# A change to a kernel

A Trainium2 kernel in raw Bass. Each change is traced through the code before it is run; then its result is given, and at the end why.

## The inputs

From the reference program:

~~~python
D_MODEL = 1024
BATCH = 1
SEQ = 512
DEPTH = 1
DEC_BATCH = 8
DEC_SEQ = 4
PAST_LEN = 4096
PAGE_SIZE = 128
MLA_HEADS = 8
QK_NOPE_DIM = 64
QK_ROPE_DIM = 32
V_HEAD_DIM = 64
Q_LORA_RANK = 384
KV_LORA_RANK = 256
KV_CACHE_DIM = KV_LORA_RANK + QK_ROPE_DIM
ROPE_THETA = 10000.0
MLA_SCALE = (QK_NOPE_DIM + QK_ROPE_DIM) ** -0.5
Q_BLOCK = 128
LRU_WIDTH = D_MODEL // 2
LRU_BLOCKS = 8
LRU_BLOCK_DIM = LRU_WIDTH // LRU_BLOCKS
LRU_C = 8.0
CONV_WIDTH = 4
MIX_OUT = MLA_HEADS * V_HEAD_DIM + LRU_WIDTH
IN_PROJ_DIM = Q_LORA_RANK + KV_LORA_RANK + QK_ROPE_DIM + 2 * LRU_WIDTH
IN_SPLITS = (Q_LORA_RANK, Q_LORA_RANK + KV_LORA_RANK, Q_LORA_RANK + KV_LORA_RANK + QK_ROPE_DIM,
             Q_LORA_RANK + KV_LORA_RANK + QK_ROPE_DIM + LRU_WIDTH)
N_MEM = 256
MEM_HEADS = 4
MEM_HEAD_DIM = D_MODEL // MEM_HEADS
D_FF = 4 * D_MODEL
EPS = 1e-6
F32 = jnp.float32
kernel_name = "hybrid_mla_rglru_memory_decode_step"
~~~

The reference program's inputs, by name, type and shape:

~~~text
x_prompt: float32 [1, 512, 1024]
x_sample: float32 [8, 4, 1024]
cache_mla: float32 [1, 320, 128, 288]
cache_mem_k: float32 [1, 8, 256, 4, 256]
cache_mem_v: float32 [1, 8, 256, 4, 256]
state_lru_h: float32 [1, 8, 512]
state_conv: float32 [1, 8, 3, 512]
page_table: int32 [8, 32]
mem_prompt: float32 [1, 256, 1024]
norm_mix_g: float32 [1, 1024]
w_in: float32 [1, 1024, 1696]
q_norm_g: float32 [1, 384]
w_q_up: float32 [1, 384, 768]
kv_norm_g: float32 [1, 256]
w_uk: float32 [1, 256, 8, 64]
w_uv: float32 [1, 256, 8, 64]
conv_w: float32 [1, 4, 512]
conv_b: float32 [1, 512]
lru_w_a: float32 [1, 8, 64, 64]
lru_b_a: float32 [1, 512]
lru_w_x: float32 [1, 8, 64, 64]
lru_b_x: float32 [1, 512]
lru_lambda: float32 [1, 512]
w_out: float32 [1, 1024, 1024]
norm_mem_g: float32 [1, 1024]
mem_norm_g: float32 [1, 1024]
w_mem_q: float32 [1, 1024, 1024]
w_mem_k: float32 [1, 1024, 1024]
w_mem_v: float32 [1, 1024, 1024]
w_mem_o: float32 [1, 1024, 1024]
norm_mlp_g: float32 [1, 1024]
w_up: float32 [1, 1024, 4096]
w_down: float32 [1, 4096, 1024]
final_norm_g: float32 [1024]
~~~

## The kernel

This version passes the check below. Parts that the changes do not touch are left out, as marked.

~~~python
import concourse.bass as bass
from concourse import mybir
from contextlib import ExitStack
F32 = mybir.dt.float32
F32R = mybir.dt.float32r
I32 = mybir.dt.int32
U32 = mybir.dt.uint32
ALU = mybir.AluOpType
ACT = mybir.ActivationFunctionType
AX = mybir.AxisListType.X
D, TP, BD, TD = 1024, 512, 8, 4
TS = BD * TD
T = TP + TS
HALF = T // 2
KD = D // 128
# ... lines 16 to 42 left out
T_OUT, T_MQ, T_MO, T_MLP = 44, 52, 60, 68
# ... lines 44 to 50 left out
BANK_OF = (0, 2, 3, 0, 1, 3, 2)
# ... lines 52 to 63 left out
def build(nc, x_prompt, x_sample, cache_mla, cache_mem_k, cache_mem_v, state_lru_h, state_conv, page_table,
# ... lines 65 to 71 left out
    with ctx:
# ... lines 73 to 76 left out
        def at(name, shape, dt, offset):
            return nc.alloc_sbuf_tensor_at(name, shape, dt, offset=offset)
# ... lines 79 to 102 left out
        act_hi = keep("act_hi", [128, KD, T], F32R)
        act_lo = keep("act_lo", [128, KD, T], F32R)
# ... lines 105 to 123 left out
        M0 = P0 + 36864
# ... lines 125 to 172 left out
        nmn = at("nmn", [128, 2], F32, M0 + 37344)
        pTs = at("pTs", [128, 512], F32, M0 + 37440)
        qrc = at("qrc", [128, BD * 32], F32, M0 + 50112)
        ctxn = at("ctxn", [128, 512], F32, M0 + 41792)
        qlat = at("qlat", [128, 2, BD, 32], F32, M0 + 43968)
        qropez = at("qropez", [128, BD, 128], F32, M0 + 46016)
        ps = [at("ps0", [128, 512], F32, M0 + 50112), at("ps1", [128, 512], F32, R0)]
        pick = at("pick", [128, 32], F32, M0 + 52160)
        wuv = at("wuv", [128, 2, 512], F32, COS0)
        ctxh = at("ctxh", [128, NH, CR], F32, Q0)
        pnT = at("pnT", [32, 256], F32, Q0 + 16384)
        ml = at("ml", [32, 2, 9, BD], F32, M0 + 18432)
        wt = at("wt", [32, 9, BD], F32, M0 + 19072)
        mx = at("mx", [32, BD], F32, M0 + 19456)
        wq = at("wq", [128, 18], F32, M0 + 19520)
        wd = at("wd", [128, 16, 32], F32, M0 + 19648)
        fin = at("fin", [128, 2, CR], F32, M0 + 21760)
        ctxa = at("ctxa", [128, 2, BD, 32], F32, M0 + 23808)
        mp = at("mp", [128, 2, M], F32, M0)
        mpT = at("mpT", [128, 2, 2, 512], F32, M0 + 2048)
        kcT = at("kcT", [128, 8, 4, 128], F32, M0)
        kv = [at(f"kv{i}", [128, 2, D], F32, o) for i, o in enumerate(
            [P0 + 8192 * i for i in range(4)] + [M0 + 16384 + 8192 * i for i in range(3)])]
        kv7 = [at(f"kv7{m}", [128, D], F32, o) for m, o in enumerate((P0 + 32768, R0))]
        zq = at("zq", [128, 8, 288], F32, M0 + 40960)
        sps = at("sps", [128, 256], F32, M0 + 50176)
        sctx = at("sctx", [128, 256], F32, M0 + 51200)
        msm = at("msm", [128, 3, 16], F32, M0 + 52224)
        sst = at("sst", [128, 4], F32, M0 + 52416)
        qm = at("qm", [128, KD, T], F32, Q0)
# ... lines 203 to 209 stand in the diff
        b12 = at("b12", [128, 4, HALF], F32, M0 + 43520)
        r1 = at("r1", [128, 4, HALF], F32, M0 + 47872)
        pw_hi = at("pw_hi", [128, 7, 512], F32R, S0)
        pw_lo = at("pw_lo", [128, 7, 512], F32R, S0 + 14336)
        rx_lo = at("rx_lo", [128, 4, 3 * HALF], F32R, S0 + 28672)
        rx = at("rx", [128, 3 * HALF], F32, S0 + 41728)
        praw = [at(f"praw{z}", [128, 2, 2, 512], F32, o) for z, o in enumerate((Q0, S0 + 44992))]
        rx_hi = at("rx_hi", [128, 4, 3 * HALF], F32R, Q0 + 8192)
        yn = at("yn", [128, 5, D], F32, P0)
        gps = ctx.enter_context(nc.psum_tensor("gps", [128, 4, 512], F32))
        aux = ctx.enter_context(nc.psum_tensor("aux", [128, 4, 512], F32))
        ident_in, const_in, vec_in, side_in = sem("ident_in"), sem("const_in"), sem("vec_in"), sem("side_in")
        x_in = [sem(f"x_in{i}") for i in range(5)]
        mem_in = sem("mem_in")
        raw_in = [sem(f"raw_in{i}") for i in range(2)]
        raw_rest = [sem(f"raw_rest{i}") for i in range(2)]
        w_ready, pool_step, w_half, w_hi = sem("w_ready"), sem("pool_step"), sem("w_half"), sem("w_hi")
        tile_done = sem("tile_done")
        tile_free = [sem("tile_free0"), sem("tile_free1")]
        dve_step, act_step = sem("dve_step"), sem("act_step")
        pool_set = sem("pool_set")
        side_T, vec_ok = sem("side_T"), sem("vec_ok")
        xt_T, xt_a, xt_d = sem("xt_T"), sem("xt_a"), sem("xt_d")
        nm_sqa, nm_sum, nm_used, nm_var, nm_rs, nm_t, nm_hi, nm_lo = (
            sem(f"nm_{s}") for s in ("sqa", "sum", "used", "var", "rs", "t", "hi", "lo"))
        nx_hi, nx_lo, nx_sq, nx_acc, nx_ps, nx_var, nx_rt = (
            sem(f"nx_{s}") for s in ("hi", "lo", "sq", "acc", "ps", "var", "rt"))
        mn_a, mn_d, mn_hi, mn_lo = (sem(f"mn_{s}") for s in ("a", "d", "hi", "lo"))
        kr_ok = sem("kr_ok")
        mem_half, mem_T, mem_ev, mem_out = sem("mem_half"), sem("mem_T"), sem("mem_ev"), [sem("mem_out0"), sem("mem_out1")]
        xc_ok, lg_ps, lg_e, lg_r, lg_a, lg_v, lg_s, lg_u = (
            sem(f"lru_{s}") for s in ("conv", "gates", "exp", "sig", "a", "v", "sqrt", "u"))
        gl_sq, gl_z, gl_e, gl_t, gl_hi, gl_lo = (sem(f"gelu_{s}") for s in ("sq", "z", "e", "t", "hi", "lo"))
        tail_ok, tail_ev = sem("tail_ok"), sem("tail_ev")
        sp_a, sp_d = sem("softplus_act"), sem("softplus_dve")
        q_raw, q_swap, q_rope, q_ok = sem("q_raw"), sem("q_swap"), sem("q_rope"), sem("q_ok")
        row_T, row_ev, row_out = sem("row_T"), sem("row_ev"), [sem("row_out0"), sem("row_out1")]
        v_ok, k_rope, k_ok = sem("v_ok"), sem("k_rope"), sem("k_ok")
        at_s, at_nm, at_exp, at_p, at_T, at_pT, at_pv, at_hi, at_lo = (
            sem(f"at_{s}") for s in ("s", "nm", "exp", "p", "T", "pT", "pv", "hi", "lo"))
        wk_T, wk_ev, ql_ps, ql_ok = sem("wk_T"), sem("wk_ev"), sem("ql_ps"), sem("ql_ok")
        page_in = [sem(f"page_in{r}") for r in range(4)]
        g_rope = sem("g_rope")
        idx_ok = sem("idx_ok")
        new_pe, new_dve, new_act = sem("new_pe"), sem("new_dve"), sem("new_act")
        g_T, g_ta, g_td, g_S, g_max, g_exp, g_PT, g_pe, g_V, g_cb = (
            sem(f"g_{s}") for s in ("T", "ta", "td", "S", "max", "exp", "PT", "pe", "V", "cb"))
        fold_pe, fold_dve, fold_act = sem("fold_pe"), sem("fold_dve"), sem("fold_act")
        kv_in = [sem(f"kv_in{i}") for i in range(8)]
        ks_zero, ks_q, ks_T, ks_ea, ks_ed, ks_S, ks_max, ks_exp, ks_p, ks_pT, ks_z, ks_pv, ks_o, ks_hi, ks_lo = (
            sem(f"ks_{s}") for s in ("zero", "q", "T", "ea", "ed", "S", "max", "exp", "p", "pT", "z", "pv", "o",
                                     "hi", "lo"))
        res_ok = sem("res_ok")
        mlp_r, mlp_sq, mlp_hi, mlp_lo = sem("mlp_relu"), sem("mlp_sq"), sem("mlp_hi"), sem("mlp_lo")
        mlp_mix = sem("mlp_mix")
        pair_sum, pair_lo_d, pair_ps, pair_ev, pair_cp = (sem(f"pair_{z}") for z in ("sum", "lo_d", "ps", "ev", "cp"))
        pair_raw, pair_hi, pair_lo_p = raw_rest, w_hi, w_half
        y_T, y_a, y_d, y_out = sem("y_T"), sem("y_a"), sem("y_d"), sem("y_out")
        block = ctx.enter_context(nc.Block())
        def cols(name, i=0):
            o = VEC[name][0] + i
            return vec[:, o:o + 1]
# ... lines 272 to 277 stand in the diff
                    5: raw[:, 1, 1, :], 6: raw[:, 0, 1, :]}[i]
        def low_ready(q, i):
# ... lines 280 to 287 stand in the diff
            return where[:, n, :]
        def steps(ap):
            return ap.rearrange("p (b t) -> p b t", t=TD)
        kp = lambda w: w.rearrange("(k p) n -> p k n", p=128)
        win_v, wmk_v, wmv_v = kp(w_in[0]), kp(w_mem_k[0]), kp(w_mem_v[0])
        wqu_v = w_q_up[0].rearrange("(k p) (h e) -> p k h e", p=128, e=DN + DR)
        wuk_v = w_uk[0].rearrange("(k p) h d -> p k (h d)", p=128)
        wuv_v = w_uv[0].rearrange("(k p) h d -> p k (h d)", p=128)
        wout_v, wmq_v, wmo_v, wup_v = kp(w_out[0]), kp(w_mem_q[0]), kp(w_mem_o[0]), kp(w_up[0])
        wdn_v = w_down[0].rearrange("(g k p) n -> g p k n", p=128, k=KD)
        by_pairs = lambda c: c.rearrange("(p m) h d -> p m (h d)", m=2)
        def kv_of(slot, m):
            return kv[slot][:, m, :] if slot < 7 else kv7[m][:, :]
        rows_of_pages = cache_mla[0].rearrange("a (e k) n -> (a e) (k n)", e=8)
        @block.sync
        def _(sp):
            sp.dma_start(ident[:, :], t_ident).then_inc(ident_in, 16)
            for i in range(4):
                sp.dma_start(xs[:, i, :], x_prompt[0, 128 * i:128 * i + 128, :]).then_inc(x_in[i], 16)
            sp.dma_start(xs[0:TS, 4, :], x_sample.rearrange("b t n -> (b t) n")).then_inc(x_in[4], 16)
            def load_unit(u, src, n):
                if u >= 2:
                    sp.wait_ge(w_ready, u - 1)
                k = src.shape[1]
                sp.dma_start(wraw[:, u % 2, 0:n].rearrange("p (k n) -> p k n", k=k), src).then_inc(raw_in[u % 2], 16)
            for i in range(2):
                load_unit(i, win_v[:, :, IN_COLS[i]:IN_COLS[i] + 128], 1024)
            sp.wait_ge(pool_set, 2)
            for m, w in enumerate((lru_w_a, lru_w_x)):
                pairs = w[0].rearrange("(a two) d e -> two d a e", two=2)
# ... lines 318 to 450 left out
        def _(pool):
# ... lines 452 to 454 left out
            def split(slot, n, k, first_raw, used):
# ... lines 456 to 461 left out
                nc.gpsimd.tensor_tensor(wlo[:, slot, 0:n], wraw[:, slot, 0:n], whi[:, slot, 0:n].bitcast(F32),
                                        ALU.subtract).then_inc(w_ready, 1)
            def split_first():
                pool.wait_ge(raw_in[0], 16)
                for z in range(2):
# ... lines 467 to 470 left out
                    nc.gpsimd.tensor_tensor(wlo[:, 0, part], wraw[:, 0, part], whi[:, 0, part].bitcast(F32),
                                            ALU.subtract).then_inc((w_half, w_ready)[z], 1)
            def split_rest(u):
                slot = u % 2
                pool.wait_ge(raw_in[slot], 16 * (u // 2 + 1))
                for z in range(2):
                    part = slice(512 * z, 512 * z + 512)
                    pool.wait_ge(w_hi, 2 * (u - U_MK) + z + 1)
                    ins = nc.gpsimd.tensor_tensor(wlo[:, slot, part], wraw[:, slot, part],
                                                  whi[:, slot, part].bitcast(F32), ALU.subtract)
# ... lines 481 to 485 left out
            def pair_low(q, i):
                pool.wait_ge(pair_hi, HI_0 + 7 * q + i + 1)
                nc.gpsimd.tensor_tensor(pw_lo[:, i, :], block_of(q, i), pw_hi[:, i, :].bitcast(F32), ALU.subtract
                                        ).then_inc(pair_lo_p, 1)
            for u in range(U_MLP + 8 * GROUPS):
# ... lines 491 to 515 left out
                if u == 2:
                    pool.wait_ge(ident_in, 32)
                    pool.wait_ge(nx_var, 3)
# ... lines 519 to 535 left out
        def _(pe):
            def free_tile(t):
                if t >= 2:
                    pe.wait_ge(tile_free[t % 2], t // 2)
# ... lines 540 to 548 left out
            T_PARTS = (slice(0, HALF), slice(HALF, T))
            def weights(slot, n, w, k, lo, width):
                return (whi, wlo)[w][:, slot, k * n + lo:k * n + lo + width]
            def act_tile(u, t, first=None, src=(act_hi, act_lo)):
# ... lines 553 to 557 left out
                product(lambda a: gps[:, 2 * (t % 2) + a, 0:HALF], KD,
                        lambda w, k: weights(u % 2, 128, w, k, 0, 128),
                        lambda x, k, part: src[x][:, k, part], T_PARTS, first).then_inc(tile_done, 1)
            def norm_sum(j, sq, banks):
                pe.wait_ge(nm_sum, j + 1)
                for a in range(2):
                    mm = nc.tensor.matmul(aux[:, banks[a], 0:HALF], ones[:, :], sq[:, a * HALF:(a + 1) * HALF],
# ... lines 565 to 579 left out
            def all_sum(j):
                pe.wait_ge(nx_acc, 7 * j)
                for a in range(2):
                    mm = nc.tensor.matmul(aux[:, a, 0:HALF], ones[:, :], acc[:, a * HALF:(a + 1) * HALF],
# ... lines 584 to 619 left out
            for i in range(14):
# ... lines 621 to 623 left out
                if i == 1:
                    pe.wait_ge(vec_ok, 2)
                    pe.wait_ge(nx_var, 4)
# ... lines 627 to 639 left out
            def key_rope_swap():
                pe.wait_ge(const_in, 16 * 22)
                pe.wait_ge(nm_var, 2)
                pe.wait_ge(tile_free[0], 4)
                for a in range(2):
                    mm = nc.tensor.matmul(aux[64:96, a, 0:HALF], swap[64:96, :], kr[64:96, a * HALF:(a + 1) * HALF],
# ... lines 646 to 661 left out
            def value_tile(n):
                u, p = U_MK + n, (n - 8) // 2
                pe.wait_ge(w_half, n + 2)
                if n % 2 == 0:
                    pe.wait_ge(tile_free[p % 2], T_MV // 2 + 2 * (p // 2))
# ... lines 667 to 679 left out
            def mem_turn(n):
                pe.wait_ge(tile_free[n % 2], (T_MK + n) // 2 + 1)
# ... lines 682 to 698 left out
            def q_swap_(a):
# ... lines 700 to 702 left out
                for z in range(2):
                    for j in range(4):
                        r = slice(32 * j, 32 * j + 32)
                        mm = nc.tensor.matmul(aux[r, z, 0:HALF], swap[r, :], qr[r, a, z * HALF:(z + 1) * HALF],
# ... lines 707 to 721 left out
            for i in range(6):
# ... lines 723 to 725 left out
                product(lambda a: gps[:, 2 * (t % 2) + a, 0:HALF], 3,
# ... lines 727 to 759 left out
            def absorb():
                pe.wait_ge(wk_ev, 4)
                pe.wait_ge(tile_free[1], (T_UK + 3) // 2 + 1)
# ... lines 763 to 791 left out
            for n in range(4 * H + 5):
# ... lines 793 to 822 left out
                if m >= 0 and m % 2:
# ... lines 824 to 827 left out
                    if m == 9:
                        pe.wait_ge(tile_free[0], (T_UK + 2) // 2 + 1)
# ... lines 830 to 918 left out
            def out_part(i, a, ks):
                for k in ks:
                    for s, (w, x) in enumerate(((0, 0), (1, 0), (0, 1))):
                        mm = nc.tensor.matmul(gps[:, 2 * i + a, 0:HALF], weights(i, 128, w, k, 0, 128),
                                              (act_hi, act_lo)[x][:, k, T_PARTS[a]],
# ... lines 924 to 929 left out
            pe.wait_ge(tile_free[0], T_OUT // 2)
            pe.wait_ge(tile_free[1], T_OUT // 2)
# ... lines 932 to 986 left out
            def key_turn(n):
# ... lines 988 to 992 left out
                elif n % 2 == 0:
                    pe.wait_ge(tile_free[n // 2], T_MO // 2)
# ... lines 995 to 1053 left out
                        pe.wait_ge(at_pT, A_N + m - 1)
                    for mt in range(2):
                        mm = nc.tensor.transpose(aux[:, 2 + m % 2, 128 * mt:128 * mt + 128],
                                                 mp[:, m % 2, 128 * mt:128 * mt + 128], ident[:, :])
                    mm.then_inc(at_T, 1)
                if n == 4 * MH + 2:
                    pe.wait_ge(ks_o, 1)
                    pe.wait_ge(at_exp, A_N + 4 * MH)
                    for dd in range(2):
                        mm = nc.tensor.transpose(aux[:, 1, 128 * dd:128 * dd + 128], sctx[:, 128 * dd:128 * dd + 128],
                                                 ident[:, :])
                    mm.then_inc(ks_pT, 1)
                m = n - 3
                if m >= 0 and m % 4 == 3:
                    h = m // 4
                    pe.wait_ge(at_pT, A_N + m + 1)
                    for dd in range(2):
                        o = 2 * h + dd
                        if o >= 4:
                            pe.wait_ge(at_lo, 4 + o - 3)
                        for mt in range(2):
                            mm = nc.tensor.matmul(gps[:, o % 4, :], memV[:, mt, 128 * o:128 * o + 128],
                                                  mpT[:, h % 2, mt, :], start=(mt == 0), stop=(mt == 1))
                        mm.then_inc(at_pv, 1)
            pe.wait_ge(ks_lo, 1)
            for i in range(8):
                act_tile(U_MO + i, T_MO + i, (lambda k: pe.wait_ge(at_lo, 4 + k + 1)) if i == 0 else None)
            def moving(i, k, lo):
                x, r = (act_hi, act_lo)[lo], (rx_hi, rx_lo)[lo]
                return {0: x[:, k, low], 1: x[:, k, high], 2: r[:, k, HALF:2 * HALF], 3: x[:, 4 + k, low],
# ... lines 1084 to 1090 stand in the diff
                        pe.wait_ge(*low_ready(q, i))
                        if i == 3:
                            pe.wait_ge(pair_cp, q + 1)
                        if i == 5:
                            pe.wait_ge(pair_ev, 7 * q + 2)
                        if i == 6:
                            pe.wait_ge(pair_ev, 7 * q + 1)
                    if p == 0:
                        if i < 2:
                            pe.wait_ge(mlp_lo, 16 * g + 2 * k + i + 1)
                        else:
                            pe.wait_ge(mlp_lo, 16 * g + 8 + 2 * k + (1 if i in (3, 6) else 2))
                    for n, (w, x) in enumerate(((0, 0), (1, 0), (0, 1))):
                        mm = nc.tensor.matmul(out, (pw_hi, pw_lo)[w][:, i, 128 * k:128 * k + 128], moving(i, k, x),
                                              start=(first_use and k == 0 and n == 0), stop=(k == 3 and n == 2),
                                              skip_group_check=True)
                if 3 in ks:
                    mm.then_inc(pair_ps, 1)
            def down_pair(q):
# ... lines 1110 to 1123 stand in the diff
                for i in (2, 3, 4):
                    pair_part(q, i, range(3, 4))
                pair_part(q, 5, range(4))
                pair_part(q, 6, range(4))
# ... lines 1128 to 1135 stand in the diff
                        all_sum(2)
                for p in range(PAIRS):
                    down_pair(4 * g + p)
            def y_turn(i, z):
                n = 128 if i < 4 else TS
                if (i, z) == (3, 1):
                    pe.wait_ge(y_a, 1)
                elif (i, z) == (4, 0):
                    pe.wait_ge(y_a, 2)
                elif (i, z) == (4, 1):
                    pe.wait_ge(y_d, 1)
                for k in range(4):
                    pe.wait_ge(nx_hi, 24 + 4 * z + k + 1)
                    mm = nc.tensor.transpose(y_bank(i, z)[0:n, 128 * k:128 * k + 128],
                                             XG[:, 4 * z + k, 128 * i:128 * i + n], ident[:, :])
                mm.then_inc(y_T, 1)
            pe.wait_ge(nx_var, 6)
            pe.wait_ge(pair_ev, 7 * 15 + 5)
            for i, z in Y_ORDER[:3]:
                y_turn(i, z)
            pe.wait_ge(nx_acc, 20)
            for i in range(5):
                n = 128 if i < 4 else TS
                nc.tensor.matmul(aux[0:n, 3, i:i + 1], acc[:, 128 * i:128 * i + n], ones[:, 0:1],
                                 start=(i == 0), stop=True, skip_group_check=True)
            pe.wait_ge(nx_sq, 5 + 8 * 3)
            for i in range(5):
                n = 128 if i < 4 else TS
                mm = nc.tensor.matmul(aux[0:n, 3, i:i + 1], sqb[1][:, (KD - 1) % 2, 128 * i:128 * i + n], ones[:, 0:1],
                                      start=False, stop=True, skip_group_check=True)
            mm.then_inc(nx_ps, 1)
            pe.wait_ge(pair_ev, 7 * 16)
# ... lines 1168 to 1170 left out
        def _(act):
            count = [0]
            def step(ins):
                count[0] += 1
                ins.then_inc(act_step, 1)
                act.wait_ge(act_step, count[0])
# ... lines 1177 to 1188 left out
            def row_square(i, n):
                act.wait_ge(nx_var, 1)
                if i:
                    act.wait_ge(nx_sq, i)
                nc.scalar.activation(junk[0:n, :], xs[0:n, i, :], ACT.Square, accum_out=rsx[0:n, i:i + 1]
                                     ).then_inc(nx_sq, 1)
            for i in range(5):
                n = 128 if i < 4 else TS
                act.wait_ge(xt_T, 2 * i + 1)
                nc.scalar.copy(XT[:, 0:4, 128 * i:128 * i + n],
# ... lines 1199 to 1203 left out
            def square_of(j, k):
# ... lines 1205 to 1208 left out
                nc.scalar.activation(acc[:, :] if k == 0 else sqb[j > 1][:, k % 2, :], XT[:, k, :], ACT.Square
# ... lines 1210 to 1212 left out
            for k in range(KD):
                if k == 4:
                    act.wait_ge(xt_d, 5)
                raw_hi(act_hi[:, k, :], k, "norm_mix_g")
            for i in range(2, 5):
                row_square(i, 128 if i < 4 else TS)
            act.wait_ge(nx_var, 2)
            nc.scalar.activation(rsx[:, 0:5], rsx[:, 0:5], ACT.Sqrt).then_inc(nx_rt, 1)
            def norm_square(n, src, t):
                act.wait_ge(tile_free[t % 2], t // 2 + 1)
                nc.scalar.activation(sq_qc[:, n, :], src, ACT.Square).then_inc(nm_sqa, 1)
# ... lines 1224 to 1226 left out
            def norm_hi(j, t_of, hi_of, kt):
                for k in range(kt):
                    act.wait_ge(nm_t, NORM_BASE[j] + k + 1)
                    nc.scalar.copy(hi_of(k), t_of(k)).then_inc(nm_hi, 1)
            act.wait_ge(mem_in, 32)
            for m in range(2):
                nc.scalar.activation(mjunk[:, :], xs[:, m, :], ACT.Square, accum_out=nba[:, m:m + 1]).then_inc(mn_a, 1)
# ... lines 1234 to 1248 left out
            def weight_hi(n, z):
# ... lines 1250 to 1259 left out
                nc.scalar.copy(whi[:, u % 2, part], wraw[:, u % 2, part]).then_inc(w_hi, 1)
            def mem_copy(n):
                t = T_MK + n
                act.wait_ge(tile_done, t + 1)
                nc.scalar.copy(memKT[:, n, :], gps[:, 2 * (t % 2), 0:M]).then_inc(tile_free[t % 2], 1)
            def value_copy(p):
# ... lines 1266 to 1268 left out
                nc.scalar.copy(memV[:, :, 256 * p:256 * p + 256], gps[:, 2 * (p % 2):2 * (p % 2) + 2, 0:256]
                               ).then_inc(tile_free[p % 2], 2)
                if p == 3:
                    act.wait_ge(tile_free[0], T_QU // 2)
                    act.wait_ge(tile_free[1], T_QU // 2)
                    act.dma_start(mem_v_out[0, 0].rearrange("(m p) h d -> p m (h d)", p=128), memV[:, :, :]
                                  ).then_inc(y_out, 16)
            def mem_rows(n):
# ... lines 1277 to 1279 left out
                nc.scalar.copy(knat[:, n % 2, :, :], aux[:, 3, 0:M].rearrange("p (m n) -> p m n", m=2)
# ... lines 1281 to 1322 left out
            def gelu_square(w):
                nc.scalar.activation(lt[:, w, :], gate[:, w, :], ACT.Square).then_inc(gl_sq, 1)
# ... lines 1325 to 1327 left out
            def gelu_hi(w):
                act.wait_ge(gl_t, w + 1)
                nc.scalar.copy(act_hi[:, 4 + w, :], lt[:, w, :]).then_inc(gl_hi, 1)
# ... lines 1331 to 1335 left out
            for n in range(1, 17):
# ... lines 1337 to 1349 left out
                if n in (4, 5, 6):
                    if n == 4:
                        act.wait_ge(lg_v, NW)
                        act.wait_ge(tile_free[0], T_MK // 2)
                        act.wait_ge(tile_free[1], T_MK // 2)
# ... lines 1355 to 1366 left out
            nc.scalar.copy(tnat[:, :], aux[0:48, 2, :]).then_inc(tail_ev, 1)
            def row_copy(i):
# ... lines 1369 to 1376 left out
                nc.scalar.copy(dst, aux[0:n, 3, 0:ROW]).then_inc(row_ev, 1)
# ... lines 1378 to 1382 left out
            for i in range(6):
                t = T_QU + i
                act.wait_ge(tile_done, t + 1)
                if i < 2:
                    step(nc.scalar.activation(halves(qr[:, i, :]), gps[:, 2 * (t % 2):2 * (t % 2) + 2, 0:HALF],
                                              ACT.Copy, scale=MLA_SCALE))
                else:
                    for e in range(2):
                        step(nc.scalar.activation(halves(q[0:64, 2 * (i - 2) + e, :]),
                                                  gps[64 * e:64 * e + 64, 2 * (t % 2):2 * (t % 2) + 2, 0:HALF],
                                                  ACT.Copy, scale=MLA_SCALE))
                act.sem_inc(tile_free[t % 2], 1)
# ... lines 1395 to 1399 left out
            for i in range(4):
                t = T_UV + i
                act.wait_ge(tile_done, t + 1)
                step(nc.scalar.copy(vn[:, i, :], gps[:, 2 * (t % 2), :]))
                act.sem_inc(tile_free[t % 2], 1)
                act.sem_inc(v_ok, 1)
            def k_copy(j):
# ... lines 1407 to 1410 left out
                nc.scalar.copy(Kb[0:64, (2 * j) % 4, :], gps[0:64, 2 * (t % 2), :]).then_inc(k_ok, 1)
                nc.scalar.copy(Kb[0:64, (2 * j + 1) % 4, :], gps[64:128, 2 * (t % 2), :]).then_inc(k_ok, 1)
                act.wait_ge(k_ok, 2 * j + 2)
                act.sem_inc(tile_free[t % 2], 1)
# ... lines 1415 to 1417 left out
            for n in range(4 * H + 7):
# ... lines 1419 to 1428 left out
                if 0 <= m < 4 * H:
# ... lines 1430 to 1433 left out
                    nc.scalar.copy(pT[:, m % 2, 0:i + 1, 128 * i:128 * i + 128],
# ... lines 1435 to 1437 left out
                if m >= 0 and m % 8 == 7:
                    j = m // 8
                    act.wait_ge(at_pv, 4 * j + 4)
                    nc.scalar.copy(act_hi[:, j, 0:TP], gps[:, 3 - 3 * (j % 2), :]).then_inc(at_hi, 1)
# ... lines 1442 to 1446 left out
            def turned(n):
                for k in range(8 * n, 8 * n + 8, 2):
                    act.wait_ge(g_T, k + 1)
                    i = k % 8
                    nc.scalar.copy(cT[:, i // 4, 512 * (i % 4):512 * (i % 4) + 512], gps[:, (k + 1) % 4, :]).then_inc(g_ta, 1)
            def keep_ctx(n):
                act.wait_ge(g_V, n + 1)
                nc.scalar.copy(ctxh[:, n, :], aux[:, 3, 0:256]).then_inc(g_cb, 1)
# ... lines 1455 to 1471 left out
            nc.scalar.copy(act_hi[:, 0:4, TP:T], aux[:, 3, 0:4 * TS].rearrange("p (k n) -> p k n", k=4)
                           ).then_inc(fold_act, 1)
            def raw_norm(j, gain):
# ... lines 1475 to 1478 left out
                act.wait_ge(nx_var, 4 + j)
# ... lines 1480 to 1482 left out
            for n in range(0, BD * MH, 2):
# ... lines 1484 to 1486 left out
                nc.scalar.copy(kcT[:, n % 8, :, :], gps[:, n % 4, :].rearrange("p (a n) -> p a n", a=4)
# ... lines 1488 to 1491 left out
            for n in range(4 * MH + 3):
# ... lines 1493 to 1499 left out
                if 0 <= m < 4 * MH:
                    h, i = divmod(m, 4)
                    act.wait_ge(at_T, A_N + m + 1)
                    if i == 0 and h >= 2:
                        act.wait_ge(at_pv, 2 * H + 2 * (h - 1))
                    nc.scalar.copy(mpT[:, h % 2, :, 128 * i:128 * i + 128],
                                   aux[:, 2 + m % 2, 0:M].rearrange("p (k n) -> p k n", n=128)).then_inc(at_pT, 1)
                if n == 4 * MH + 2:
                    act.wait_ge(ks_pT, 2)
                    nc.scalar.copy(act_hi[:, :, TP:T].rearrange("p (h e) n -> p e h n", e=2),
                                   aux[:, 1, 0:256].rearrange("p (e h n) -> p e h n", e=2, h=MH)).then_inc(ks_hi, 1)
                m = n - 3
                if m >= 0 and m % 4 == 3:
                    for o in (2 * (m // 4), 2 * (m // 4) + 1):
                        act.wait_ge(at_pv, 2 * H + o + 1)
                        nc.scalar.copy(act_hi[:, o, 0:TP], gps[:, o % 4, :]).then_inc(at_hi, 1)
                if n == 4 * MH:
                    act.wait_ge(ks_pv, 1)
                    nc.scalar.copy(sctx[:, :], aux[:, 0, 0:MD]).then_inc(ks_o, 1)
            raw_norm(2, "norm_mlp_g")
            def pair_high(q, i):
                if i in (1, 2, 4, 6):
                    act.wait_ge(pair_sum, 4 * q + {1: 1, 2: 2, 4: 3, 6: 4}[i])
                else:
                    act.wait_ge(pair_raw[q % 2], REST_0 + 32 * (q // 2 + 1))
                if q:
                    act.wait_ge(pair_ps, 7 * (q - 1) + i + 1)
                nc.scalar.copy(pw_hi[:, i, :], block_of(q, i)).then_inc(pair_hi, 1)
            def pair_copy(q):
# ... lines 1529 to 1551 stand in the diff
                if j < 4:
                    nc.scalar.copy(act_hi[:, j, high], r1[:, j, :]).then_inc(mlp_hi, 1)
                else:
                    nc.scalar.copy(rx_hi[:, j - 4, :], rx[:, :]).then_inc(mlp_hi, 1)
            def final_high(k):
                act.wait_ge(res_ok, 16 + k + 1)
                if k < KD - 1:
                    raw_hi(XG[:, k, :], k, "final_norm_g")
                square_of(3, k)
                if k == KD - 1:
                    raw_hi(XG[:, k, :], k, "final_norm_g")
            HIGH_AFTER = {0: (0, 1, 2, 3), 2: (4, 5, 6)}
            for g in range(GROUPS):
                for j in range(8):
                    up_high(8 * g + j)
                    if j == 7:
                        pair_copy(4 * g)
                    mix_high(8 * g + j)
                    for i in HIGH_AFTER[j] if j in HIGH_AFTER else ():
                        pair_high(4 * g, i)
                for p in range(PAIRS):
                    pair = 4 * g + p
                    if p:
                        pair_copy(pair)
                    if p < PAIRS - 1:
                        for i in (0, 1, 2):
                            pair_high(pair + 1, i)
                    if g == GROUPS - 1 and p:
                        final_high(2 * p - 2)
                        final_high(2 * p - 1)
# ... lines 1582 to 1586 left out
            act.wait_ge(nx_var, 7)
            nc.scalar.activation(rsx[:, 0:5], rsx[:, 0:5], ACT.Sqrt).then_inc(nx_rt, 1)
            act.wait_ge(nx_var, 8)
# ... lines 1590 to 1599 left out
        def _(dve):
            count = [0]
            loop = [0]
            def step(ins):
                count[0] += 1
                ins.then_inc(dve_step, 1)
                dve.wait_ge(dve_step, loop[0] + count[0])
            V = nc.vector
            V.memset(rsx[:, :], 1.0).then_inc(nx_var, 1)
# ... lines 1609 to 1619 left out
            def raw_lo(lo, hi, k, gain, n):
                dve.wait_ge(nx_hi, n)
                V.scalar_tensor_tensor(out=lo, in0=XT[:, k, :], scalar=cols(gain, k), in1=hi.bitcast(F32),
                                       op0=ALU.mult, op1=ALU.subtract).then_inc(nx_lo, 1)
            def norm_var(j, rs, dim, banks):
                dve.wait_ge(nm_used, j + 1)
                step(V.tensor_scalar(halves(rs), aux[:, banks[0]:banks[1] + 1, 0:HALF], 1.0 / dim, EPS,
# ... lines 1627 to 1629 left out
            for k in range(KD):
                raw_lo(act_lo[:, k, :], act_hi[:, k, :], k, "norm_mix_g", k + 1)
                if k == 5:
                    dve.wait_ge(nx_sq, 5)
                    V.tensor_scalar(rsx[:, 0:5], rsx[:, 0:5], 1.0 / D, EPS, ALU.mult, ALU.add).then_inc(nx_var, 1)
                if k == 6:
                    dve.wait_ge(nx_rt, 1)
                    V.reciprocal(rsx[:, 0:5], rsx[:, 0:5]).then_inc(nx_var, 1)
            dve.wait_ge(nx_var, 3)
# ... lines 1639 to 1648 left out
            V.tensor_copy(rs0[:, TP:T], aux[:, 3, 0:TS]).then_inc(nx_var, 1)
            dve.wait_ge(nx_var, 4)
# ... lines 1651 to 1658 left out
            def scaled(t, dst):
                dve.wait_ge(tile_done, t + 1)
                V.tensor_tensor(halves(dst), gps[:, 2 * (t % 2):2 * (t % 2) + 2, 0:HALF], halves(rs0[:, :]), ALU.mult
                                ).then_inc(tile_free[t % 2], 1)
            def lru_in(w):
# ... lines 1664 to 1666 left out
                step(V.tensor_tensor(lx[:, w, 3:3 + HALF], gps[:, p, 0:HALF], rs0[:, 0:HALF], ALU.mult))
                step(V.tensor_tensor(lx[:, w, 3 + HALF:3 + TP], gps[:, p + 1, 0:TP - HALF], rs0[:, HALF:TP], ALU.mult))
                V.tensor_tensor(lxs[:, w, :, 3:7], steps(gps[:, p + 1, TP - HALF:HALF]), steps(rs0[:, TP:T]), ALU.mult
                                ).then_inc(tile_free[t % 2], 1)
            def conv(w):
                n = TP + 56
                cw = lambda j: vec[:, VEC["conv_w"][0] + NW * j + w:VEC["conv_w"][0] + NW * j + w + 1]
                dve.wait_ge(tile_free[(I_LX + w) % 2], (I_LX + w) // 2 + 1)
# ... lines 1675 to 1709 left out
            for k in range(KD):
                dve.wait_ge(mn_hi, KD)
                V.scalar_tensor_tensor(out=mT_lo[:, k, :], in0=aux[:, k // 2, (k % 2) * 256:(k % 2) * 256 + 256],
                                       scalar=cols("mem_norm_g", k), in1=mT_hi[:, k, :].bitcast(F32),
                                       op0=ALU.mult, op1=ALU.subtract).then_inc(mn_lo, 1)
# ... lines 1715 to 1725 left out
            V.tensor_tensor(halves(kr[64:96, :]), gps[64:96, 0:2, 0:HALF], halves(rs0[64:96, :]), ALU.mult
                            ).then_inc(tile_free[0], 1)
# ... lines 1728 to 1761 left out
            def norm_lo(j, t_of, hi_of, lo_of, kt):
                for k in range(kt):
                    dve.wait_ge(nm_hi, NORM_BASE[j] + k + 1)
                    V.tensor_tensor(lo_of(k), t_of(k), hi_of(k).bitcast(F32), ALU.subtract).then_inc(nm_lo, 1)
# ... lines 1766 to 1770 left out
            step(V.tensor_tensor(halves(lt[R, 3, :]), aux[R, 0:2, 0:HALF], halves(sinT[R, :]), ALU.mult))
# ... lines 1772 to 1802 left out
            for w in range(NW):
                dve.wait_ge(gl_hi, w + 1)
                V.tensor_tensor(act_lo[:, 4 + w, :], lt[:, w, :], act_hi[:, 4 + w, :].bitcast(F32), ALU.subtract
                                ).then_inc(gl_lo, 1)
            for a in range(2):
                dve.wait_ge(q_swap, a + 1)
                V.tensor_tensor(halves(ntq[:, :]), aux[:, 0:2, 0:HALF], halves(sinT[:, :]), ALU.mult).then_inc(q_rope, 1)
# ... lines 1810 to 1857 left out
            for n in range(4 * H + 8):
# ... lines 1859 to 1877 left out
                if m >= 0 and m % 8 == 7:
                    j = m // 8
                    dve.wait_ge(at_hi, j + 1)
                    V.tensor_tensor(act_lo[:, j, 0:TP], gps[:, 3 - 3 * (j % 2), :], act_hi[:, j, 0:TP].bitcast(F32),
                                    ALU.subtract).then_inc(at_lo, 1)
# ... lines 1883 to 1915 left out
            V.tensor_tensor(wt[:, :, :], ml[:, 0, :, :], mx[:, :].unsqueeze(1).to_broadcast([32, 9, BD]), ALU.subtract
# ... lines 1917 to 1934 left out
            V.tensor_tensor(act_lo[:, 0:4, TP:T], aux[:, 3, 0:4 * TS].rearrange("p (k n) -> p k n", k=4),
                            act_hi[:, 0:4, TP:T].bitcast(F32), ALU.subtract).then_inc(fold_dve, 1)
            def residual(t, k):
                dve.wait_ge(tile_done, t + 1)
                x = halves(XT[:, k, :])
                step(V.tensor_tensor(x, gps[:, 2 * (t % 2):2 * (t % 2) + 2, 0:HALF], x, ALU.add))
                dve.sem_inc(tile_free[t % 2], 1)
# ... lines 1942 to 1947 left out
            def raw_norm(j, t0, gain):
# ... lines 1949 to 1954 left out
                step(V.tensor_scalar(halves(rsn[:, :]), aux[:, 0:2, 0:HALF], 1.0 / D, EPS, ALU.mult, ALU.add))
                V.reciprocal(rsn[:, :], rsn[:, :]).then_inc(nx_var, 1)
                dve.wait_ge(nx_rt, j + 1)
            raw_norm(1, T_OUT, "norm_mem_g")
            for i in range(8):
                t = T_MQ + i
                dve.wait_ge(tile_done, t + 1)
                step(V.tensor_tensor(halves(qm[:, i, :]), gps[:, 2 * (t % 2):2 * (t % 2) + 2, 0:HALF],
                                     halves(rsn[:, :]), ALU.mult))
                dve.sem_inc(tile_free[t % 2], 1)
# ... lines 1965 to 1984 left out
            for n in range(4 * MH + 3):
# ... lines 1986 to 1997 left out
                if n == 4 * MH + 2:
                    dve.wait_ge(ks_hi, 1)
                    V.tensor_tensor(act_lo[:, :, TP:T].rearrange("p (h e) n -> p e h n", e=2),
                                    aux[:, 1, 0:256].rearrange("p (e h n) -> p e h n", e=2, h=MH),
                                    act_hi[:, :, TP:T].bitcast(F32).rearrange("p (h e) n -> p e h n", e=2), ALU.subtract
                                    ).then_inc(ks_lo, 1)
                m = n - 3
                if m >= 0 and m % 4 == 3:
                    for o in (2 * (m // 4), 2 * (m // 4) + 1):
                        dve.wait_ge(at_hi, 4 + o + 1)
                        V.tensor_tensor(act_lo[:, o, 0:TP], gps[:, o % 4, :], act_hi[:, o, 0:TP].bitcast(F32),
                                        ALU.subtract).then_inc(at_lo, 1)
            raw_norm(2, T_MO, "norm_mlp_g")
            def pair_sums(q, n):
                raw = praw[q % 2]
                if n == 0:
                    dve.wait_ge(pair_raw[q % 2], REST_0 + 32 * (q // 2 + 1))
                    if q:
                        dve.wait_ge(pair_lo_d, 3 * q)
                    V.tensor_tensor(s_sum[:, :], raw[:, 1, 0, :], raw[:, 1, 1, :], ALU.add).then_inc(pair_sum, 1)
                elif n == 1:
                    dve.wait_ge(pair_sum, 4 * q + 1)
                    V.tensor_tensor(raw[:, 1, 0, :], raw[:, 0, 0, :], raw[:, 1, 0, :], ALU.add).then_inc(pair_sum, 1)
                elif n == 2:
                    dve.wait_ge(pair_sum, 4 * q + 2)
                    dve.wait_ge(pair_lo_p, HALF_0 + 4 * q + 1)
                    V.tensor_tensor(raw[:, 0, 0, :], s_sum[:, :], raw[:, 0, 0, :], ALU.add).then_inc(pair_sum, 1)
                else:
                    dve.wait_ge(pair_sum, 4 * q + 3)
                    dve.wait_ge(pair_lo_p, HALF_0 + 4 * q + 3)
                    V.tensor_tensor(raw[:, 0, 1, :], raw[:, 0, 0, :], raw[:, 0, 1, :], ALU.add).then_inc(pair_sum, 1)
            def pair_low(q, i):
                dve.wait_ge(pair_hi, HI_0 + 7 * q + i + 1)
                V.tensor_tensor(pw_lo[:, i, :], block_of(q, i), pw_hi[:, i, :].bitcast(F32), ALU.subtract
                                ).then_inc(pair_lo_d, 1)
            def up_tile(n):
                j, t = n % 8, T_MLP + n
                dve.wait_ge(tile_done, t + 1)
                if n >= 2:
                    dve.wait_ge(mlp_sq, n - 1)
                V.scalar_tensor_tensor(out=halves(mr[:, n % 2, :]), in0=gps[:, 2 * (t % 2):2 * (t % 2) + 2, 0:HALF],
                                       scalar=0.0, in1=halves(rsn[:, :]), op0=ALU.max, op1=ALU.mult
                                       ).then_inc(mlp_r, 1)
# ... lines 2041 to 2069 stand in the diff
                a, b, c, d = (out[:, z, 0:HALF] for z in range(4))
                if p:
                    pair_low(q, 6)
                dve.wait_ge(pair_ps, 7 * q + 2)
                V.tensor_tensor(x22, x22, c, ALU.subtract).then_inc(pair_ev, 1)
                if ahead:
                    pair_sums(q + 1, 0)
                    pair_sums(q + 1, 1)
                dve.wait_ge(pair_ps, 7 * q + 3)
                dve.wait_ge(pair_ev, 7 * q + 1)
                V.tensor_tensor(x22, d, x22, ALU.add).then_inc(pair_ev, 1)
                if ahead:
                    pair_low(q + 1, 1)
                dve.wait_ge(pair_ps, 7 * q + 4)
                V.tensor_tensor(x11, a, x11, ALU.add).then_inc(pair_ev, 1)
                if last and p:
                    gather_square(3, 2 * p - 2)
                    gather_square(3, 2 * p - 1)
                if ahead:
                    pair_sums(q + 1, 2)
                dve.wait_ge(pair_ps, 7 * q + 5)
                dve.wait_ge(pair_cp, q + 1)
                V.tensor_tensor(b, b, p1s[q % 2][:, :], ALU.add).then_inc(pair_ev, 1)
                dve.wait_ge(pair_ev, 7 * q + 4)
                V.tensor_tensor(x22, x22, b, ALU.subtract)
                V.tensor_tensor(x21, x21, b, ALU.subtract)
                V.tensor_tensor(x12, b, x12, ALU.add).then_inc(pair_ev, 1)
                if ahead:
                    pair_sums(q + 1, 3)
                dve.wait_ge(pair_ps, 7 * q + 6)
                dve.wait_ge(pair_ev, 7 * q + 5)
                V.tensor_tensor(x21, d, x21, ALU.add).then_inc(pair_ev, 1)
                if last:
                    dve.wait_ge(pair_ev, 7 * q + 6)
# ... lines 2104 to 2107 left out
                V.tensor_tensor(x12, c, x12, ALU.add).then_inc(pair_ev, 1)
                if last:
                    dve.wait_ge(pair_ev, 7 * q + 7)
# ... lines 2111 to 2130 left out
            V.tensor_scalar(rsx[0:TS, 4:5], aux[0:TS, 3, 4:5], 1.0 / D, EPS, ALU.mult, ALU.add).then_inc(nx_var, 1)
            dve.wait_ge(nx_rt, 4)
            V.reciprocal(rsx[:, 0:5], rsx[:, 0:5]).then_inc(nx_var, 1)
            dve.wait_ge(nx_var, 8)
# ... lines 2135 to 2179 left out
~~~

## The check

Each version is built for the chip and then run in the instruction-level simulator with its race detector on. The run must end, and the outputs must be finite and agree with the reference within bounds. A version can fail by a data race, a semaphore race, a deadlock, NaN or inf, wrong values, a read of memory that it has not written, or a refusal by the build. The simulator fills memory that was never written with NaN and refuses most reads of bytes that still belong to an earlier tile. The race detector takes semaphore waits and drains, with what follows from them, as order. Queue order serves between TensorE's matmuls and transposes, except in the row-tile case below; on another engine it does not order a compute instruction's write after an earlier compute instruction's read, whatever the distance. It also counts as data races, when nothing orders them, two engines on one PSUM bank and 32-partition quadrant, reads included; two matmuls from different row tiles of one tiling mode into one bank and quadrant; and two Pool instructions in which different Q7 cores both read or both write the same 16 partitions, the cores being counted from each operand's start partition. A wait on an engine's compute instruction covers its earlier compute instructions. Most reads of SBUF or PSUM bytes last written under another tensor's name are refused, padding included.

## Change 1, to the kernel above

~~~diff
--- before.py
+++ after.py
@@ -203,7 +203,6 @@
         h2_hi = at("h2_hi", [128, KD, T], F32R, M0)
         h2_lo = at("h2_lo", [128, KD, T], F32R, M0 + 17408)
         mr = at("mr", [128, 2, T], F32, M0 + 34816)
-        ms = at("ms", [128, T], F32, M0 + 39168)
         XG = at("XG", [128, KD, T], F32, M0)
         p1s = [at(f"p1s{z}", [128, HALF], F32, M0 + 34816 + 2176 * z) for z in range(2)]
         s_sum = at("s_sum", [128, 512], F32, M0 + 41344)
@@ -272,6 +271,8 @@
         def halves(t):
             return t.rearrange("p (a n) -> p a n", a=2)
         low, high = slice(0, HALF), slice(HALF, T)
+        def squared(n):
+            return aux[:, 2 * (n % 2):2 * (n % 2) + 2, 0:HALF]
         def block_of(q, i):
             raw = praw[q % 2]
             return {0: raw[:, 0, 0, :], 1: s_sum[:, :], 2: raw[:, 1, 0, :], 3: raw[:, 0, 1, :], 4: raw[:, 0, 0, :],
@@ -280,8 +281,8 @@
             if i in POOL_LOW:
                 return pair_lo_p, HALF_0 + 4 * q + POOL_LOW.index(i) + 1
             return pair_lo_d, 3 * q + DVE_LOW.index(i) + 1
-        Y_BANKS = (((aux, 0), (aux, 1)), ((aux, 2), (gps, 2)), ((gps, 0), (gps, 3)), ((gps, 1), (aux, 0)),
-                   ((aux, 2), (aux, 1)))
+        Y_BANKS = (((aux, 0), (aux, 1)), ((gps, 2), (aux, 2)), ((gps, 0), (gps, 3)), ((gps, 1), (aux, 0)),
+                   ((gps, 2), (aux, 1)))
         Y_ORDER = [(0, 0), (1, 0), (2, 0), (3, 0), (0, 1), (1, 1), (2, 1), (3, 1), (4, 0), (4, 1)]
         def y_bank(i, z):
             where, n = Y_BANKS[i][z]
@@ -1084,7 +1085,7 @@
                         4: r[:, k, 0:HALF], 5: r[:, k, 2 * HALF:3 * HALF], 6: x[:, 4 + k, high]}[i]
             def pair_part(q, i, ks):
                 g, p = divmod(q, PAIRS)
-                out = (aux, gps)[p % 2][:, BANK_OF[i], 0:HALF]
+                out = (gps, aux)[p % 2][:, BANK_OF[i], 0:HALF]
                 first_use = i in (0, 1, 2, 4)
                 for k in ks:
                     if k == 0:
@@ -1110,14 +1111,16 @@
                 g, p = divmod(q, PAIRS)
                 if q >= 2:
                     pe.wait_ge(pair_ev, 7 * (q - 1))
+                if p == 0:
+                    pe.wait_ge(tile_free[0], (T_MLP + 8 * g + 8) // 2)
                 if p == 1:
-                    for z in range(2):
-                        pe.wait_ge(tile_free[z], (T_MLP + 8 * g + 8) // 2)
+                    pe.wait_ge(mlp_lo, 16 * g + 16)
                 if p:
                     for i in range(7):
                         pair_part(q, i, range(4))
                     return
                 pair_part(q, 0, range(4))
+                pe.wait_ge(tile_free[1], (T_MLP + 8 * g + 8) // 2)
                 pair_part(q, 1, range(4))
                 for i in (2, 3, 4):
                     pair_part(q, i, range(3))
@@ -1128,8 +1131,8 @@
             for g in range(GROUPS):
                 for j in range(8):
                     v = 8 * g + j
-                    if g and j < 2:
-                        pe.wait_ge(pair_ev, 7 * (4 * g - 1) + (5, 7)[j])
+                    if g and j == 0:
+                        pe.wait_ge(pair_ev, 7 * (4 * g - 1))
                     act_tile(U_MLP + v, T_MLP + v, (lambda k: pe.wait_ge(nx_lo, 16 + k + 1)) if v == 0 else None,
                              (h2_hi, h2_lo))
                     if v == 0:
@@ -1529,23 +1532,27 @@
                 act.wait_ge(pair_ps, 7 * q + 1)
                 if q >= 2:
                     act.wait_ge(pair_ev, 7 * (q - 1))
-                nc.scalar.copy(p1s[q % 2][:, :], (aux, gps)[q % 2][:, 0, 0:HALF]).then_inc(pair_cp, 1)
+                nc.scalar.copy(p1s[q % 2][:, :], (gps, aux)[q % 2][:, 0, 0:HALF]).then_inc(pair_cp, 1)
             def up_high(n):
                 g, j = divmod(n, 8)
                 act.wait_ge(mlp_r, n + 1)
-                if n:
-                    act.wait_ge(mlp_lo, 2 * n)
+                if n == 0:
+                    act.wait_ge(nx_var, 6)
+                if n >= 2:
+                    act.wait_ge(mlp_lo, 2 * (n - 1))
                 if g and j == 0:
                     act.wait_ge(pair_ps, 28 * g)
+                if g and j < 2:
+                    act.wait_ge(pair_ev, 28 * g)
                 if j < 4:
-                    nc.scalar.activation(ms[:, low], mr[:, n % 2, low], ACT.Square)
+                    nc.scalar.activation(squared(n)[:, 0, :], mr[:, n % 2, low], ACT.Square)
                     nc.scalar.activation(b12[:, j, :], mr[:, n % 2, high], ACT.Square).then_inc(mlp_sq, 1)
                     act.wait_ge(mlp_sq, n + 1)
-                    nc.scalar.copy(act_hi[:, j, low], ms[:, low]).then_inc(mlp_hi, 1)
+                    nc.scalar.copy(act_hi[:, j, low], squared(n)[:, 0, :]).then_inc(mlp_hi, 1)
                 else:
-                    nc.scalar.activation(ms[:, :], mr[:, n % 2, :], ACT.Square).then_inc(mlp_sq, 1)
+                    nc.scalar.activation(squared(n), halves(mr[:, n % 2, :]), ACT.Square).then_inc(mlp_sq, 1)
                     act.wait_ge(mlp_sq, n + 1)
-                    nc.scalar.copy(act_hi[:, j, :], ms[:, :]).then_inc(mlp_hi, 1)
+                    nc.scalar.copy(halves(act_hi[:, j, :]), squared(n)).then_inc(mlp_hi, 1)
             def mix_high(n):
                 j = n % 8
                 act.wait_ge(mlp_mix, n + 1)
@@ -2041,29 +2048,30 @@
                 dve.wait_ge(mlp_r, n + 1)
                 dve.sem_inc(tile_free[t % 2], 1)
                 dve.wait_ge(mlp_sq, n + 1)
+                x = squared(n)
                 if j < 4:
-                    V.tensor_tensor(r1[:, j, :], ms[:, low], b12[:, j, :], ALU.subtract).then_inc(mlp_mix, 1)
+                    V.tensor_tensor(r1[:, j, :], x[:, 0, :], b12[:, j, :], ALU.subtract).then_inc(mlp_mix, 1)
                     dve.wait_ge(mlp_mix, n + 1)
                     dve.wait_ge(mlp_hi, 2 * n + 1)
-                    V.tensor_tensor(act_lo[:, j, low], ms[:, low], act_hi[:, j, low].bitcast(F32), ALU.subtract
+                    V.tensor_tensor(act_lo[:, j, low], x[:, 0, :], act_hi[:, j, low].bitcast(F32), ALU.subtract
                                     ).then_inc(mlp_lo, 1)
                     dve.wait_ge(mlp_hi, 2 * n + 2)
                     V.tensor_tensor(act_lo[:, j, high], r1[:, j, :], act_hi[:, j, high].bitcast(F32), ALU.subtract
                                     ).then_inc(mlp_lo, 1)
                 else:
-                    V.tensor_tensor(rx[:, HALF:2 * HALF], b12[:, j - 4, :], ms[:, high], ALU.subtract)
-                    step(V.scalar_tensor_tensor(out=rx[:, 0:HALF], in0=r1[:, j - 4, :], scalar=-1.0, in1=ms[:, high],
+                    V.tensor_tensor(rx[:, HALF:2 * HALF], b12[:, j - 4, :], x[:, 1, :], ALU.subtract)
+                    step(V.scalar_tensor_tensor(out=rx[:, 0:HALF], in0=r1[:, j - 4, :], scalar=-1.0, in1=x[:, 1, :],
                                                 op0=ALU.mult, op1=ALU.subtract))
-                    V.tensor_tensor(rx[:, 2 * HALF:3 * HALF], ms[:, low], rx[:, 0:HALF], ALU.add).then_inc(mlp_mix, 1)
+                    V.tensor_tensor(rx[:, 2 * HALF:3 * HALF], x[:, 0, :], rx[:, 0:HALF], ALU.add).then_inc(mlp_mix, 1)
                     dve.wait_ge(mlp_hi, 2 * n + 1)
-                    V.tensor_tensor(act_lo[:, j, :], ms[:, :], act_hi[:, j, :].bitcast(F32), ALU.subtract
+                    V.tensor_tensor(halves(act_lo[:, j, :]), x, halves(act_hi[:, j, :].bitcast(F32)), ALU.subtract
                                     ).then_inc(mlp_lo, 1)
                     dve.wait_ge(mlp_hi, 2 * n + 2)
                     V.tensor_tensor(rx_lo[:, j - 4, :], rx[:, :], rx_hi[:, j - 4, :].bitcast(F32), ALU.subtract
                                     ).then_inc(mlp_lo, 1)
             def down_pair(q):
                 g, p = divmod(q, PAIRS)
-                out = (aux, gps)[p % 2]
+                out = (gps, aux)[p % 2]
                 last, ahead = g == GROUPS - 1, p < PAIRS - 1
                 x21, x22 = XT[:, 2 * p, low], XT[:, 2 * p, high]
                 x11, x12 = XT[:, 2 * p + 1, low], XT[:, 2 * p + 1, high]
~~~

### Trace

1. Hunks in order.
- `ms` (SBUF) is removed.
- New `squared(n)`: PSUM `aux` banks 2(n%2) and 2(n%2)+1, columns 0:HALF (272).
- `Y_BANKS`: (1,0) becomes gps 2, (1,1) aux 2, (4,0) gps 2.
- PE `pair_part`: even p writes `gps`, odd p writes `aux`.
- PE `down_pair`: p=0 waits on `tile_free[0]` and later `tile_free[1]`; p=1 waits `mlp_lo` ≥ 16g+16.
- PE up loop: a single wait `pair_ev` ≥ 7(4g−1) at j=0.
- ACT `pair_copy` source swapped; `up_high` squares into PSUM, with new waits on `nx_var`, `mlp_lo`, `pair_ev`.
- DVE `up_tile` reads `x = squared(n)` in place of `ms`.
- DVE `down_pair` output swapped.

2. Legality. ACT writes fp32 into PSUM, a 4-byte dtype. Each DVE instruction has one PSUM tensor input (`x`); `b12`, `r1`, `act_hi`, `rx` are SBUF. Shapes: `squared(n)` is [128,2,272], matching `halves(...)`. 272 fp32 is 1088 bytes, inside a bank. The operands are legal.

3. Who touches the `squared(n)` bank within one n? Take n=0 (j<4, aux bank 0). ACT:
`activation(squared(n)[:, 0, :], ..., Square)`; `activation(b12...)...then_inc(mlp_sq, 1)`; `act.wait_ge(mlp_sq, n + 1)`; `copy(act_hi[:, j, low], squared(n)[:, 0, :]).then_inc(mlp_hi, 1)`.
DVE in `up_tile`: `dve.wait_ge(mlp_sq, n + 1)`; then `V.tensor_tensor(r1[:, j, :], x[:, 0, :], b12[:, j, :], ...).then_inc(mlp_mix, 1)`; only after it come `wait_ge(mlp_mix, n + 1)` and `wait_ge(mlp_hi, 2 * n + 1)`.

4. Is the ACT copy ordered against the DVE `r1` instruction? Both are released by the same value, `mlp_sq` = 1. The ACT copy waits on nothing from DVE later than `mlp_r` ≥ 1 (the relu, earlier than `r1`). The DVE `r1` instruction waits on nothing from ACT later than `mlp_sq` ≥ 1, which the b12 activation raises before the copy. The DVE wait on `mlp_hi` ≥ 1, which the copy raises, stands after the `r1` instruction. ACT waits on `mlp_mix` only in `mix_high`, after the copy. So neither precedes the other. With `ms` in SBUF these were two reads of SBUF and harmless. Now both read aux bank 0, partitions 0–127, all four quadrants. The Trainium skill, page "PSUM — Partial Sum Buffer", states that any two engines on one bank and quadrant collide, a ScalarE read with a VectorE read included, and the check counts this as a data race. The fault is present at n=0.

5. Same pattern at j≥4, e.g. n=4 (aux banks 0, 1). ACT: `copy(halves(act_hi[:, j, :]), squared(n))` after `mlp_sq` ≥ 5 reads both banks. DVE after `mlp_sq` ≥ 5 issues three reads of `x[:, 1, :]`, `x[:, 1, :]`, `x[:, 0, :]` before `wait_ge(mlp_hi, 9)`. Again unordered; the same holds at the last trip, n=31 (banks 2, 3).

6. Is an earlier fault met at the first square, n=0? Last aux 0–1 reader: DVE `raw_norm(2)` reading `aux[:, 0:2, 0:HALF]` after `all_sum(2)`, followed by the reciprocal incrementing `nx_var`. Count: memset 1, k=5 gives 2, k=6 gives 3, `rs0` copy 4, `raw_norm(1)` 5, `raw_norm(2)` 6. `act.wait_ge(nx_var, 6)` covers that read; also `mlp_r` ≥ 1 follows it on DVE. The PE write by `all_sum(2)` precedes the DVE read through lines left out. n=1 uses banks 2–3, last used by the attention transposes, read by ACT itself with `at_pT` increments; PE waited on those before the tile that feeds `mlp_r`. No earlier fault here.

7. Reuse of the square banks across n. `act.wait_ge(mlp_lo, 2 * (n - 1))`: for n=2, `mlp_lo` ≥ 2 means both low instructions of n=0 are done, the first of them the last reader of bank 0; ACT's own copy of n=0 is covered because DVE waited on `mlp_hi` before them. `b12[:, j]` is read at n=j and n=j+4; rewritten at n=j+8 after `mlp_lo` ≥ 2(j+7), past 2(j+5). Closed by that wait. `rx` rewrite at n+1 by DVE follows `mlp_hi` ≥ 2n+2. Closed.

8. Pairs on aux. q=1 writes aux after `mlp_lo` ≥ 16, which covers all DVE reads of n=6, 7 and, through `mlp_hi`, the ACT copies. Next group: q=3 is on aux; ACT waits `pair_ev` ≥ 28g before squaring n=8, 9, the seventh increment of q=3. `pair_copy(3)` read of aux 0 precedes DVE's `pair_cp` wait, hence is covered.

9. Pairs on gps. q=0: i=0 writes bank 0 after `tile_free[0]` ≥ (68+8)/2 = 38; t=74 is the 38th even tile, so banks 0–1 are free. i=1, 2 write banks 2, 3 after `tile_free[1]` ≥ 38, tile t=75. Up tiles of group 1 write gps after `pair_ev` ≥ 7·3 = 21, the end of q=2, the last gps pair. Both close.

10. Deadlock? ACT at n=8 waits `pair_ev` ≥ 28. DVE reaches that with `pair_cp` ≥ 4 and `pair_hi` for q=3, all issued by ACT in the p loop of group 0 before `up_high(8)`; `mlp_r` ≥ 9 is waited first and comes after DVE's `down_pair(3)`. PE q=1 needs `mlp_lo` ≥ 16, which DVE gives before its `down_pair` calls. ACT `pair_copy(0)` at j=7 needs `pair_ps` ≥ 1, needing `tile_free[0]` ≥ 38 and `mlp_lo` ≤ 7: met. No cycle appears.

11. Final transposes. q=15 is on aux, q=14 on gps. After `pair_ev` ≥ 110: (0,0) writes aux 0, read by DVE as `a` (increment 108) and by `pair_copy` (before 109); (1,0) gps 2 and (2,0) gps 0 belong to q=14, done at 105. aux 3 (`d`) is written after `nx_acc` ≥ 20; whether that follows increment 111 depends on lines left out. aux 2 and aux 1 come after `pair_ev` ≥ 112. The evacuating lines are left out.

12. Weighing. The bank reuse waits close, no deadlock shows, operands are legal. The ScalarE copy and the VectorE `r1` instruction read aux bank 0 with no order between them at n=0, on every schedule as the detector counts order, and again at every n. This is the first fault met. The forecast is a data race, a PSUM bank conflict.

Verdict before the run: it fails with a data race (chance of passing: 4 in 100).

### Result

The version failed with a data race.

~~~text
PsumBankConflict: PSUM bank conflict (core 0): Activation READ(aux) and the earlier DVE READ(aux) both use PSUM bank 4, partitions 0-31, and nothing orders them: the earlier instruction is DVE instruction #623 and engine Activation is only synchronized with DVE instructions through #622.
Prior Instruction I-12928 : DVE TensorTensor wait:S[mlp_sq]>=1 out=[dt.float32@r1_178_set:[[1088, 128], [1, 272]]] in=[dt.float32@aux_set:[[2048, 128], [1, 272]], dt.float32@b12_177_set:[[1088, 128], [1, 272]]] op=AluOpType.subtract  update:S[mlp_mix]++1
Current Instruction I-10899 : ACT TensorCopy wait:S[mlp_sq]>=1 out=[dt.float32r@act_hi_65_set:[[4352, 128], [1, 272]]] in=[dt.float32@aux_set:[[2048, 128], [1, 272]]]  update:S[mlp_hi]++1
~~~

## Trying a fix

Steps 4 and 5 found this fault. I-10899 is the ScalarE copy and I-12928, DVE #623, the `r1` subtraction; both wait only for `mlp_sq` >= 1 and read bank 4, aux bank 0. A repair must place `mlp_hi` >= 2n+1 before the first read of `x` in both branches.

~~~diff
--- before.py
+++ after.py
@@ -2050,4 +2050,5 @@
                 dve.wait_ge(mlp_sq, n + 1)
                 x = squared(n)
+                dve.wait_ge(mlp_hi, 2 * n + 1)
                 if j < 4:
                     V.tensor_tensor(r1[:, j, :], x[:, 0, :], b12[:, j, :], ALU.subtract).then_inc(mlp_mix, 1)
~~~

The copy in `up_high` raises `mlp_hi` to 2n+1 without waiting for `mlp_mix`, so the earlier wait orders every VectorE read after it and adds no cycle. The later waits for the same count become redundant. Bank reuse stays behind `mlp_lo`, and the `rx` rewrite stays behind the wait on `mlp_r`. The remaining risk is a hidden second fault in the final transposes, whose evacuating lines are left out; the printed waits suggest none. Chance of passing: 87 in 100.

The patched version passed the check.

The run confirms that the added wait, `dve.wait_ge(mlp_hi, 2 * n + 1)`, closes the fault in both branches of `up_tile`, and that no second fault lay behind it for the check; the patched version was not run on a chip. It is a cure, but not the only possible one, so the word "must" before the run is too strict: ScalarE's copy in `up_high` could instead wait for `mlp_mix` >= n+1, which VectorE raises after its first reads of `x` in either branch; that variant was not run. The patch gives up the overlap of the ScalarE copy with VectorE's first reads of `x`. The `mlp_sq` wait before it also becomes redundant. The printed code shows no further place to mend.

## Why change 1 failed

The deciding rule comes from the Trainium skill, page "PSUM — Partial Sum Buffer": two engines on one bank and quadrant collide, read against read included. Before the change, no wait ordered these readers either; only the placement of `ms` in SBUF made that harmless. A chip would be harmed too when the reads overlap: that page reports an error status and mostly wrong read data.

The trace in hindsight. Steps 3 and 4 decided it. The j≥4 pattern of step 5 is the same fault; no message shows it, and the patched version removes it through the same added wait. Step 6 is wrong that n=1 uses banks 2–3: for j<4 only `squared(n)[:, 0, :]` is touched, so n=1 uses aux bank 2 alone; its conclusion stands. That step also rested on left-out lines for the order of `all_sum(2)` against its reader; PE's wait on `at_pT` is printed, as `pe.wait_ge(at_pT, A_N + m + 1)`. Step 7 closes `rx` against ScalarE's read; VectorE's own read for `rx_lo` is covered by its wait on `mlp_r`. Step 11 left `aux` 3 and the evacuating lines open. The patched version differs only by one wait in `up_tile`, so those doubts are settled for the checker.

To carry over. When a buffer that both ScalarE and VectorE read moves from SBUF to PSUM, check, wherever their reads share a bank and quadrant, that one engine's reads wait on the completion of the other's. A shared wait on the producer orders neither reader against the other.
